# A change to a kernel

A Trainium2 kernel in raw Bass. Each change is traced through the code before it is run; then its result is given, and at the end why.

## The inputs

From the reference program:

~~~python
D_MODEL = 1024
BATCH = 1
SEQ = 1024
DEPTH = 1
DEC_BATCH = 8
DEC_SEQ = 4
PAST_LEN = 1024
PAGE_SIZE = 128
HEAD_DIM = 64
A_HEADS = 8
A_KV_HEADS = 2
A_GROUP = A_HEADS // A_KV_HEADS
IDX_HEADS = 8
IDX_DIM = 64
TOPK_MAX = 256
B_HEADS = 4
N_GROUPS = 3
DILATED_GROUPS = ((128, 1), (512, 4), (2048, 16))
MEM_TOKENS = 256
MEM_HEADS = 4
D_FF = ((8 * D_MODEL // 3 + 255) // 256) * 256
ROPE_THETA = 10000.0
RMS_EPS = 1e-6
BLOCK_Q = 128
A_Q = A_HEADS * HEAD_DIM
A_KV = A_KV_HEADS * HEAD_DIM
IDX_Q = IDX_HEADS * IDX_DIM
B_W = B_HEADS * HEAD_DIM
MEM_W = MEM_HEADS * HEAD_DIM
IN_SPLITS = (A_Q, A_KV, A_KV, IDX_Q, IDX_DIM, IDX_HEADS) + (B_W,) * (3 * N_GROUPS) + (D_MODEL, D_MODEL)
D_IN = sum(IN_SPLITS)
SPLIT_OFFSETS = tuple(int(c) for c in np.cumsum(IN_SPLITS)[:-1])
ATTN_SCALE = HEAD_DIM ** -0.5
IDX_SCALE = (IDX_HEADS * IDX_DIM) ** -0.5
kernel_name = "hybrid_dsa_dilated_gated_decoder_step"
~~~

The reference program's inputs, by name, type and shape:

~~~text
x_prompt: float32 [1, 1024, 1024]
x_sample: float32 [8, 4, 1024]
mem_prompt: float32 [1, 256, 1024]
cache_attn_kv: float32 [1, 80, 128, 2, 2, 64]
cache_idx_k: float32 [1, 80, 128, 64]
cache_win1_kv: float32 [1, 8, 128, 2, 4, 64]
cache_win2_kv: float32 [1, 8, 512, 2, 4, 64]
cache_win3_kv: float32 [1, 8, 1024, 2, 4, 64]
cache_mem_kv: float32 [1, 8, 256, 2, 4, 64]
page_table: int32 [8, 8]
g_mix: float32 [1, 1024]
w_in: float32 [1, 1024, 5704]
w_br_a: float32 [1, 512, 1024]
w_br_b: float32 [1, 256, 1024]
w_out: float32 [1, 1024, 1024]
g_mem: float32 [1, 1024]
w_mem_q: float32 [1, 1024, 256]
w_mem_kv: float32 [1, 1024, 512]
w_mem_o: float32 [1, 256, 1024]
g_ffn: float32 [1, 1024]
w_ffn_in: float32 [1, 1024, 5632]
w_ffn_out: float32 [1, 2816, 1024]
g_final: float32 [1024]
~~~

## The kernel

This version passes the check below. Parts that the changes do not touch are left out, as marked.

~~~python
import numpy as np
import concourse.bass as bass
from concourse import mybir
from contextlib import ExitStack
F32 = mybir.dt.float32
F32R = mybir.dt.float32r
I32 = mybir.dt.int32
ALU = mybir.AluOpType
ACT = mybir.ActivationFunctionType
AX = mybir.AxisListType.X
P = 128
D = 1024
KC = D // P
SEQ = 1024
NT = SEQ // P
# ... lines 16 to 23 left out
HD = 64
AH, AKV = 8, 2
IH = 8
BH = 4
# ... lines 28 to 83 left out
def constants():
    c = {}
    c["ident"] = np.eye(P, dtype=np.float32)
    half = HD // 2
    inv = (10000.0 ** (-np.arange(half) / half)).astype(np.float32)
# ... lines 89 to 106 left out
    c["head_mask"] = np.concatenate([(row[:, None] % AH // 4 == np.arange(AKV)[None]), (row[:, None] % BH == np.arange(BH)[None])],
# ... lines 108 to 123 left out
    def sem(name):
        handles.append(nc.alloc_semaphore(name))
        return handles[-1]
    ctx.callback(lambda: (nc.clear_and_free_semaphores(handles), nc.all_engine_barrier()))
    return sb, ps, sem
def project_and_select(nc, d, sel, spare):
    ctx = ExitStack()
    with ctx:
        sb, ps, sem = alloc(nc, ctx)
# ... lines 133 to 164 left out
        q_exp = gain[:, 0:768].rearrange("p (g h e) -> p g h e", g=3, h=BH)
# ... lines 166 to 170 left out
        hmask = flat_rope[:, 1024:1024 + AKV + BH]
# ... lines 172 to 234 left out
        s_diff = sem("s_diff")
# ... lines 236 to 250 left out
        def unit_rows(g, b):
            c = d["cache_win"][g][b]
            if g == 0:
                return c[0:P, :].unsqueeze(1)
# ... lines 255 to 263 left out
        def stores(s):
# ... lines 265 to 273 left out
            def add(dst, a, b):
                out.append((dst, z[0:r, u, a:b]))
# ... lines 276 to 291 left out
            if kind[0] == "b":
# ... lines 293 to 298 left out
                if not samp and o0 >= 0:
                    dst = d["new_win_prompt"][g]
                    if part == 0:
                        add(dst[o0:o0 + r, 0:128], 256, 384)
                    else:
                        add(dst[o0:o0 + r, 128:512], 0, 384)
# ... lines 305 to 311 left out
        with nc.Block() as block:
            @block.sync
            def _(sp):
# ... lines 315 to 375 left out
                sp.dma_start(pages[:, :], d["page_table"].rearrange("b j -> (b j)").unsqueeze(0)).then_inc(s_pages, 16)
# ... lines 377 to 389 left out
                for u in range(2):
                    sp.dma_start(w_rows[:, u:u + 1], zw[u].unsqueeze(1)).then_inc(s_row, 16)
# ... lines 392 to 413 left out
            def _(act):
# ... lines 415 to 464 left out
                def store(s):
# ... lines 466 to 472 left out
                    for dst, src in stores(s):
                        act.dma_start(dst, src).then_inc(s_store[s % 3], 16)
# ... lines 475 to 524 left out
                def exp_near():
                    act.wait_ge(s_soft, 1)
                    for g in range(3):
                        c, w = P * g, WIN_KEYS[g]
                        act.activation(probs[:, c:c + w], probs[:, c:c + w], ACT.Exp, scale=-1.0, bias=st[:, 2, g:g + 1], accum_out=st[:, 3, g:g + 1])
                        c = 384 + NS * g
                        e = act.activation(probs[:, c:c + NS], probs[:, c:c + NS], ACT.Exp, scale=-1.0, bias=st[:, 2, g:g + 1], accum_out=st[:, 4, g:g + 1])
                    e.then_inc(s_e, 1)
                    act.wait_ge(s_diff, 1)
                    act.activation(st[:, 6, :], st[:, 5, :], ACT.Exp).then_inc(s_w, 1)
# ... lines 535 to 588 left out
                for c in range(2):
                    for half in range(2):
                        r = HD * half
                        act.activation(spare[r:r + HD, NS * c:NS * c + NS], big[r:r + HD, 1, 512 * c + 2 * c + half:512 * c + P:BH], ACT.Copy)
            @block.gpsimd
            def _(pool):
                def split_lo(n, j):
# ... lines 596 to 598 left out
                    pool.tensor_tensor(w_lo[:, n % 2, 4 * j:4 * j + 4, 0:w], w_raw[:, f % RAW, :, 0:w],
                                       w_hi[:, n % 2, 4 * j:4 * j + 4, 0:w].bitcast(F32), ALU.subtract).then_inc(s_wlo, 1)
                done = [0]
                def rotate(s):
# ... lines 603 to 611 left out
                    cos = rope[:, i, 0:HD].unsqueeze(1).broadcast_to([P, nh, HD])
                    nsin = rope[:, i, HD:HD + 32].unsqueeze(1).broadcast_to([P, nh, 32])
                    psin = rope[:, i, HD + 32:2 * HD].unsqueeze(1).broadcast_to([P, nh, 32])
# ... lines 615 to 635 left out
                def products(u):
# ... lines 637 to 642 left out
                    if g == 0:
                        k = k.broadcast_to([w, DS, 256])
# ... lines 645 to 666 left out
            def _(dve):
                own = [0]
                def chain(ins):
                    own[0] += 1
                    ins.then_inc(s_dve, 1)
                    dve.wait_ge(s_dve, own[0])
# ... lines 673 to 676 left out
                def normed(i):
                    r0, r = rows(i)
                    dve.wait_ge(s_sqrt, i + 1)
                    chain(dve.reciprocal(stat[0:r, i, 0:1], stat[0:r, i, 1:2]))
                    dve.scalar_tensor_tensor(out=x_in[0:r, i % 2, :], in0=x_in[0:r, i % 2, :], scalar=stat[0:r, i, 0:1],
                                             in1=gain[0:r, :], op0=ALU.mult, op1=ALU.mult).then_inc(s_xn, 1)
                def lo_norm(i):
                    r0, r = rows(i)
                    dve.wait_ge(s_nhi, i + 1)
                    for u in range(2):
                        a = dve.tensor_tensor(n_lo[:, 4 * u:4 * u + 4, r0:r0 + r],
                                              big[:, i % 2, 512 * u:512 * u + 512].rearrange("p (k c) -> p k c", c=P)[:, :, 0:r],
                                              n_hi[:, 4 * u:4 * u + 4, r0:r0 + r].bitcast(F32), ALU.subtract)
# ... lines 690 to 703 left out
                def weigh(p):
# ... lines 705 to 716 left out
                    if hp == IH // 2 - 1:
                        diag = sel[:, SEL_OFF[i] + i * P:SEL_OFF[i] + (i + 1) * P]
                        dve.wait_ge(s_acc, 2 * p + 2)
                        chain(dve.tensor_tensor(diag, diag, tri[:, :], ALU.add))
# ... lines 721 to 751 left out
                chain(dve.tensor_tensor(new, new, new_idx[:, :], ALU.add))
                for rnd in range(ROUNDS - len(WIN_UNITS)):
                    best(("s", 3, 2), rnd)
                for u, (g, b) in enumerate(WIN_UNITS):
# ... lines 756 to 760 left out
                    if u == 6:
                        dve.wait_ge(s_new, 16 * 11)
                        for h in range(BH):
# ... lines 764 to 773 left out
                chain(t)
                dve.tensor_tensor(st[:, 2, :], st[:, 0, :], st[:, 1, :], ALU.min).then_inc(s_soft, 1)
                dve.wait_ge(s_soft, 1)
                chain(dve.tensor_reduce(st[:, 7, 0:1], st[:, 2, :], AX, ALU.min))
                dve.tensor_tensor(st[:, 5, :], st[:, 7, 0:1].broadcast_to([P, 3]), st[:, 2, :], ALU.subtract).then_inc(s_diff, 1)
                dve.wait_ge(s_e, 1)
                chain(dve.tensor_tensor(st[:, 8, :], st[:, 3, :], st[:, 4, :], ALU.add))
                dve.wait_ge(s_w, 1)
                chain(dve.tensor_tensor(st[:, 9, :], st[:, 8, :], st[:, 6, :], ALU.mult))
                chain(dve.tensor_reduce(st[:, 7, 1:2], st[:, 9, :], AX, ALU.add))
                chain(dve.reciprocal(st[:, 7, 2:3], st[:, 7, 1:2]))
                chain(dve.tensor_scalar(st[:, 10, :], st[:, 6, :], st[:, 7, 2:3], None, ALU.mult))
# ... lines 786 to 792 left out
            def _(pe):
# ... lines 794 to 929 left out
                def read_values(u):
                    g, b = WIN_UNITS[u]
                    w, reads = WIN_KEYS[g], DS * BH // WIN_RES[g]
# ... lines 933 to 937 left out
                    for t in range(WIN_RES[g]):
                        col = b * DS * BH + t * BH
# ... lines 940 to 973 left out
BR, OR = 7, 5
PAGED = 6
OBW = 264
# ... lines 977 to 986 left out
def attend_window(nc, d, m_in, w_raw):
    ctx = ExitStack()
    with ctx:
        sb, ps, sem = alloc(nc, ctx)
# ... lines 991 to 994 left out
        ob_row = sb("ob_row", [P, OR, OBW])
# ... lines 996 to 1019 left out
        def width(j):
            return BH * (2 * P if has_prev(*B_JOBS[j]) else P)
# ... lines 1022 to 1025 left out
        with nc.Block() as block:
# ... lines 1027 to 1042 left out
            def _(act):
# ... lines 1044 to 1048 left out
                def exp(j):
                    act.wait_ge(s_sm, j + 1)
                    u, w = j % 3, width(j) // BH
                    for h in range(BH):
                        e = act.activation(probs[:, u, h * w:(h + 1) * w], probs[:, u, h * w:(h + 1) * w], ACT.Exp, scale=-1.0,
                                           bias=ob_row[:, j % OR, 256 + h:257 + h], accum_out=ob_row[:, j % OR, 260 + h:261 + h])
# ... lines 1055 to 1060 left out
                def take_block(j):
                    g, u = B_JOBS[j]
                    act.wait_ge(s_pv, j + 1)
                    act.activation(ob_row[:, j % OR, 0:256], p_o[:, 0:256], ACT.Copy).then_inc(s_oev, 1)
                    act.wait_ge(s_oev, j + 1)
                    act.wait_ge(s_exp, j + 1)
                    for p0, dst in block_rows(d["o_b"][g], g, u):
                        act.dma_start(dst, ob_row[p0:p0 + dst.shape[0], j % OR, :]).then_inc(s_ob[j % OR], 16)
# ... lines 1069 to 1078 left out
            def _(dve):
                def soft(j):
# ... lines 1081 to 1087 left out
                    w = width(j) // BH
                    m0 = 2 * P if a == 2 else (0 if has_prev(a, b) else P)
                    for h in range(BH):
                        c = h % 2 * 512 + h // 2 * w
                        t = dve.tensor_tensor_reduce(out=probs[:, u, h * w:(h + 1) * w], in0=p_s[:, j % 2, c:c + w],
                                                     in1=masks[:, m0:m0 + w], scale=-ATT_SCALE, scalar=3.0e38,
                                                     op0=ALU.add, op1=ALU.min, accum_out=ob_row[:, j % OR, 256 + h:257 + h])
# ... lines 1095 to 1110 left out
            def _(pe):
# ... lines 1112 to 1118 left out
                def logits(j):
# ... lines 1120 to 1124 left out
                    for h in range(BH):
# ... lines 1126 to 1141 left out
                def values(j):
# ... lines 1143 to 1150 left out
                    for h in range(BH):
# ... lines 1152 to 1201 left out
def attend_sparse(nc, d, sel, oa, kv_pages, early):
    ctx = ExitStack()
    with ctx:
        sb, ps, sem = alloc(nc, ctx)
# ... lines 1206 to 1260 left out
        with nc.Block() as block:
            @block.sync
            def _(sp):
# ... lines 1264 to 1280 left out
                sp.dma_start(pages[:, :], d["page_table"].rearrange("b j -> (b j)").unsqueeze(0)).then_inc(s_pages, 16)
# ... lines 1282 to 1297 left out
            def _(act):
# ... lines 1299 to 1322 left out
                def exp(k):
# ... lines 1324 to 1326 left out
                    act.activation(e_t[:, k % 4, :], p_s[:, k % 2, :], ACT.Exp, scale=ATT_SCALE).then_inc(s_exp, 1)
# ... lines 1328 to 1346 left out
            def _(pool):
# ... lines 1348 to 1352 left out
                def keep_window(g, b):
                    dst = d["new_win_sample"][g]
                    keep = dst.shape[1] - DS
                    have = d["cache_win"][g].shape[1]
                    pool.dma_start(dst[b, 0:keep, :], d["cache_win"][g][b, have - keep:have, :]).then_inc(s_win, 16)
# ... lines 1358 to 1372 left out
            def _(dve):
                done = [0]
                def take(t):
# ... lines 1376 to 1381 left out
                    if kind == "t":
# ... lines 1383 to 1385 left out
                        dve.reciprocal(rden[:, u, :].unsqueeze(2), src[:, :, HD:HD + 1]).then_inc(s_rd, 1)
                        done[0] += 1
                        dve.wait_ge(s_rd, done[0])
                        dve.tensor_tensor(o_row[:, u, :].rearrange("p (h e) -> p h e", h=4), src[:, :, 0:HD],
                                          rden[:, u, :].unsqueeze(2).broadcast_to([P, 4, HD]), ALU.mult).then_inc(s_tD, 1)
                        return
                    if kind == "n":
                        dve.tensor_tensor(q_m[HD:HD + AH, i % 3, :, :], p_t[HD:HD + AH, n % 2, 0:P].unsqueeze(1).broadcast_to([AH, AH, P]),
                                          ident[HD:HD + AH, HD:HD + AH].unsqueeze(2).broadcast_to([AH, AH, P]), ALU.mult).then_inc(s_tD, 1)
                        return
                    dve.wait_ge(s_tA, TAKEN_A[n])
                    if kind == "q":
                        lo = q_st[HD:P, i % 3, 4 * c:4 * c + 4, :]
                        dve.tensor_tensor(lo, src[HD:P, :, :], lo.bitcast(F32), ALU.subtract).then_inc(s_tD, 1)
                    elif kind == "k":
                        x = slice(i * P, (i + 1) * P)
                        dve.tensor_tensor(k_lo[0:HD, :, x], src[0:HD, 0:2, :], k_hi[0:HD, :, x].bitcast(F32), ALU.subtract).then_inc(s_tD, 1)
                    else:
                        x = slice(i * P, (i + 1) * P)
                        dve.tensor_tensor(oa[1][:, 2 * c:2 * c + 2, x], src[:, 0:2, :], oa[0][:, 2 * c:2 * c + 2, x].bitcast(F32),
                                          ALU.subtract).then_inc(s_tD, 1)
# ... lines 1407 to 1432 left out
            def _(pe):
# ... lines 1434 to 1472 left out
                        pe.wait_ge(s_tD, TAKEN_D[TURN_AT[("k", i, 0)]])
                    for c in range((i + 4) // 4):
                        x = MAX_AT[(i, h, c)]
                        w = min(512, n - 512 * c)
                        if x >= 2:
                            pe.wait_ge(s_mxD, x - 1)
                        pe.matmul(p_m[:, x % 2, 0:w], q_st[:, i % 3, h, :], k_hi[:, h // 4, 512 * c:512 * c + w], start=True, stop=True).then_inc(s_mx, 1)
                def scores(k):
                    i, g, c = UNITS[k]
                    if k == UNITS_TO[i]:
                        pe.wait_ge(s_tA, ready_A(i))
                        pe.wait_ge(s_tD, ready_D(i))
                        pe.wait_ge(s_qm, 2 * (i + 1))
                    if k >= 2:
                        pe.wait_ge(s_exp, k - 1)
                    out = p_s[:, k % 2, :]
                    x = slice(c * P, (c + 1) * P)
                    m = pe.matmul(out, k_hi[:, g, x], q_st[:, i % 3, 4 * g:4 * g + 4, :], start=True, stop=False)
                    m = pe.matmul(out, k_lo[0:HD + AH, g, x], q_m[0:HD + AH, i % 3, 4 * g:4 * g + 4, :], start=False, stop=not masked(i, c))
                    if masked(i, c):
                        mask = bias_t[:, i % 2, c, :] if i in SEL_TILES else tri_t[:, :]
                        m = pe.matmul(out, ident_r[:, :], mask.unsqueeze(1).broadcast_to([P, 4, P]), start=False, stop=True)
                    m.then_inc(s_sc, 1)
                def values(k):
                    i, g, c = UNITS[k]
                    n = 2 * i + g
                    pe.wait_ge(s_exp, k + 1)
                    if c == 0:
                        pe.wait_ge(s_v[i % 2], 16 * (i // 2 + 1))
                        if i >= 1:
                            pe.wait_ge(s_v[(i - 1) % 2], 16 * ((i - 1) // 2 + 1))
                        if n >= 2:
                            pe.wait_ge(s_oT, n - 1)
                    pe.matmul(p_o[0:HD + 1, n % 2, :], v_ext[:, c, g, :], e_t[:, k % 4, :], start=(c == 0), stop=(c == i)).then_inc(s_pv, 1)
                pe.wait_ge(s_const, 32)
                pe.wait_ge(s_set, 1)
                pe.wait_ge(s_idr, 1)
                pe.wait_ge(s_first, 1)
                for t in FIRST_AUX:
                    if t[0] == "max":
                        maxes(t[1], t[2])
                    else:
                        turn(t)
                for k in range(len(AUX)):
                    if k < NU:
                        scores(k)
                    for t in AUX[k]:
                        if t[0] == "max":
                            maxes(t[1], t[2])
                        else:
                            turn(t)
                    if 0 <= k - 2 < NU:
                        values(k - 2)
def attend_sample_a(nc, d, sel, oa, ob, kv_pages, spare, early):
    ctx = ExitStack()
    with ctx:
        sb, ps, sem = alloc(nc, ctx)
        ident, hmask, row_exp, q_row, k_new, v_new, pages = (early[x] for x in ("ident", "hmask", "row_exp", "q_row", "k_new", "v_new", "pages"))
        cb = sb("cb", [P, 3, NT, OBW])
        low = sb("low", [P, NT, 2, BH])
        ex = sb("ex", [P, 3, NT, BH])
        tot = sb("tot", [P, 3, NT, BH])
        ob_row = sb("ob_row3", [P, NT, 256])
        term = sb("term3", [P, NT, 256])
        q_exp = sb("q_exp", [P, 2, P])
        q_t = sb("q_t", [P, 2, P])
        k_t = sb("k_t", [P, 2, PAST])
        k_newt = sb("k_newt", [P, NS])
        kv_late = sb("kv_late", [P, DB - PAGED, NPG, 2 * P])
        probs = sb("probs3", [P, 9 * P])
        probs_t = sb("probs_t3", [P, 9, P])
        st = sb("st3", [P, 2, 6])
        o_half = sb("o_half", [P, 2, 2, HD])
        o_row = sb("o_row3", [NS, 512])
        p_x = ps("p_x3", [P, 2, 512])
        p_s = ps("p_s3", [P, 2, 512])
# ... lines 1549 to 1560 stand in the diff
        s_qexp = sem("b_qexp")
        s_pad = sem("b_pad")
        s_qt = sem("b_qt")
        s_qtev = sem("b_qtev")
        s_kt = sem("b_kt")
        s_ktev = sem("b_ktev")
        s_qk = sem("b_qk")
        s_sm = sem("b_sm")
        s_exp = sem("b_exp")
        s_pt = sem("b_pt")
        s_ptev = sem("b_ptev")
        s_pv = sem("b_pv")
        s_oh = sem("b_oh")
        s_ost = sem("b_ost")
        s_orow = sem("b_orow")
        s_ot = sem("b_ot")
        s_ohi = sem("b_ohi")
# ... lines 1578 to 1588 stand in the diff
                    sp.dma_start(kv_late[:, b, q % NPG, :], d["cache_attn_kv"][bass.ds(pg, 1), :, :].rearrange("a p c -> (a p) c")).then_inc(s_kv[b], 16)
                os_rows = d["o_s"].rearrange("r c -> (r c)").rearrange("(u p e) -> u p e", u=2, e=HD)
                for u in range(2):
                    sp.wait_ge(s_oh, u + 1)
                    sp.dma_start(os_rows[u], o_half[:, u, 1, :]).then_inc(s_ost, 16)
                sp.wait_ge(s_ost, 32)
                sp.dma_start(o_row[:, :], d["o_s"]).then_inc(s_orow, 16)
# ... lines 1596 to 1603 stand in the diff
                def keys(b):
                    if b >= 2:
                        act.wait_ge(s_qk, b - 1)
                    for c in range(2):
                        act.wait_ge(s_kt, 2 * b + c + 1)
                        act.activation(k_t[:, b % 2, 512 * c:512 * c + 512], p_x[:, c, :], ACT.Copy).then_inc(s_ktev, 1)
                def rest_high(i):
                    act.wait_ge(s_ct, i + 1)
                    act.activation(ob[0][:, :, i * P:(i + 1) * P], p_t[:, i % 2, 0:256].rearrange("p (a c) -> p a c", a=2), ACT.Copy).then_inc(s_chi, 1)
                def weights(u):
                    act.wait_ge(s_sm, u + 1)
                    act.activation(probs[:, 0:NKS], probs[:, 0:NKS], ACT.Exp, scale=-1.0, bias=st[:, u, 0:1],
                                   accum_out=st[:, u, 1:2]).then_inc(s_exp, 1)
                    for c in range(3):
                        w = min(4, 9 - 4 * c)
# ... lines 1619 to 1627 stand in the diff
                for i in range(2 * BETWEEN, NT):
                    rest_high(i)
                act.wait_ge(s_ot, 1)
                act.activation(oa[0][:, :, SEQ:T], p_n[:, 0:4 * NS].rearrange("p (a c) -> p a c", a=4), ACT.Copy).then_inc(s_ohi, 1)
# ... lines 1632 to 1637 stand in the diff
                def chain(ins):
                    own[0] += 1
                    ins.then_inc(s_dv, 1)
                    dve.wait_ge(s_dv, own[0])
                for u in range(2):
# ... lines 1643 to 1665 stand in the diff
                        dve.wait_ge(s_pt, 3)
                    dve.tensor_scalar(probs[:, 0:PAST].rearrange("p (a c) -> p a c", a=2), p_s[:, :, :], -ATT_SCALE, None, ALU.mult)
                    chain(dve.tensor_scalar(probs[:, PAST:NKS], p_n[:, 0:NS], -ATT_SCALE, None, ALU.mult))
                    dve.tensor_reduce(st[:, u, 0:1], probs[:, 0:NKS], AX, ALU.min).then_inc(s_sm, 1)
                def out(u):
                    dve.wait_ge(s_exp, u + 1)
                    chain(dve.reciprocal(st[:, u, 2:3], st[:, u, 1:2]))
                    chain(dve.tensor_scalar(st[:, u, 3:5], hmask[:, 0:2], st[:, u, 2:3], None, ALU.mult))
                    dve.wait_ge(s_pv, 4 * u + 4)
# ... lines 1675 to 1689 stand in the diff
                                      ob[0][:, :, i * P:(i + 1) * P].bitcast(F32), ALU.subtract).then_inc(s_clo, 1)
                for u in range(2):
                    soft(u)
                    for i in range(BETWEEN * u, BETWEEN * (u + 1)):
                        rest_low(i)
                    out(u)
                for i in range(2 * BETWEEN, NT):
                    rest_low(i)
                dve.wait_ge(s_obs, 1)
                dve.tensor_tensor(ob[1][:, :, SEQ:T], spare[:, 0:2 * NS].rearrange("p (c r) -> p c r", c=2), ob[0][:, :, SEQ:T].bitcast(F32), ALU.subtract)
                dve.wait_ge(s_ohi, 1)
                dve.tensor_tensor(oa[1][:, :, SEQ:T], p_n[:, 0:4 * NS].rearrange("p (a c) -> p a c", a=4),
                                  oa[0][:, :, SEQ:T].bitcast(F32), ALU.subtract)
            @block.tensor
            def _(pe):
                pe.wait_ge(s_pad, 1)
                pe.wait_ge(s_qexp, 1)
                for u in range(2):
                    pe.transpose(p_x[:, 0, u * P:(u + 1) * P], q_exp[:, u, :], ident[:, :])
                pe.transpose(p_x[:, 1, 0:NS], k_new[:, :], ident[0:NS, 0:NS]).then_inc(s_qt, 1)
                def kv_of(b):
                    return kv_pages[:, b, :, :] if b < PAGED else kv_late[:, b - PAGED, :, :]
                def turn_half(b, c):
                    if b >= PAGED and c == 0:
                        pe.wait_ge(s_kv[b - PAGED], 16 * NPG)
                    if b:
                        pe.wait_ge(s_ktev, 2 * b + c - 1)
                    else:
                        pe.wait_ge(s_qtev, 1)
                    for j in range(4):
                        t = pe.transpose(p_x[:, c, j * P:(j + 1) * P], kv_of(b)[:, 4 * c + j, 0:P], ident[:, :])
                    t.then_inc(s_kt, 1)
                def score_half(b, c):
                    u, r = b // 4, 32 * (b % 4)
                    pe.wait_ge(s_ktev, 2 * b + c + 1)
                    m = pe.matmul(p_s[r:r + 32, c, :], q_t[:, u, r:r + 32], k_t[:, b % 2, 512 * c:512 * c + 512], start=False, stop=True,
                                  skip_group_check=True)
                    if c:
                        m.then_inc(s_qk, 1)
                def bias_and_new(u):
                    if u:
                        pe.wait_ge(s_sm, 1)
                    bias = sel[0:NS, SEL_OFF["s"]:SEL_OFF["s"] + NKS]
                    for c in range(2):
                        pe.matmul(p_s[:, c, :], row_exp[:, u, :], bias[:, 512 * c:512 * c + 512], start=True, stop=False, skip_group_check=True)
# ... lines 1735 to 1742 stand in the diff
                    if i >= BETWEEN:
                        pe.wait_ge(s_ptev, 3 if i < 2 * BETWEEN else 6)
                    for c in range(2):
                        t = pe.transpose(p_t[:, i % 2, c * P:(c + 1) * P], ob_row[:, i, c * P:(c + 1) * P], ident[:, :])
                    t.then_inc(s_ct, 1)
                def values(u):
                    for c in range(3):
                        pe.wait_ge(s_exp, u + 1)
                        if c == 0:
                            pe.wait_ge(s_chi, BETWEEN * (u + 1))
                            pe.wait_ge(s_clo, BETWEEN * (u + 1))
                        if c == 2:
                            pe.wait_ge(s_ptev, 3 * u + 1)
                        for k in range(4 * c, min(4 * c + 4, 9)):
                            t = pe.transpose(p_t[:, c % 2, k % 4 * P:(k % 4 + 1) * P], probs[:, k * P:(k + 1) * P], ident[:, :])
                        t.then_inc(s_pt, 1)
                    pe.wait_ge(s_ptev, 3 * u + 3)
                    if u:
                        pe.wait_ge(s_oh, u)
                    for b in range(4):
                        r = 32 * b
                        for k in range(9):
                            v = kv_of(4 * u + b)[:, k, P:2 * P] if k < NPG else v_new[:, :]
                            m = pe.matmul(p_o[r:r + 32, 0:P], probs_t[:, k, r:r + 32], v, start=(k == 0), stop=(k == 8))
                        m.then_inc(s_pv, 1)
                turn_half(0, 0)
                turn_half(0, 1)
                for u in range(2):
                    bias_and_new(u)
                    for b in range(4 * u, 4 * u + 4):
                        for c in range(2):
                            if b + 1 < DB:
                                turn_half(b + 1, c)
                            score_half(b, c)
                    for i in range(BETWEEN * u, BETWEEN * (u + 1)):
                        turn_rows(i)
                    values(u)
                for i in range(2 * BETWEEN, NT):
                    turn_rows(i)
                pe.wait_ge(s_orow, 16)
                pe.wait_ge(s_sm, 2)
                for c in range(4):
                    t = pe.transpose(p_n[:, c * NS:(c + 1) * NS], o_row[:, c * P:(c + 1) * P], ident[0:NS, 0:NS])
                t.then_inc(s_ot, 1)
def mem_project(nc, d, km_t, vm, m_in, w_raw):
    ctx = ExitStack()
    with ctx:
        sb, ps, sem = alloc(nc, ctx)
        ident = sb("ident5", [P, P])
        m_hi = sb("m_hi", [P, KC, 2 * P], F32R)
        m_lo = sb("m_lo", [P, KC, 2 * P], F32R)
        w_hi = sb("w_hi5", [P, KC, 512], F32R)
        w_lo = sb("w_lo5", [P, KC, 512], F32R)
        k_row = sb("k_row5", [P, 2, 256])
        p_m = ps("p_m", [P, 4, 512])
        p_z = ps("p_z5", [P, 2, 512])
        p_k = ps("p_k5", [P, 512])
        s_in = sem("m_in_s")
        s_t = sem("m_t")
        s_hi = sem("m_hi_s")
        s_lo = sem("m_lo_s")
        s_whi = sem("m_whi")
        s_wlo = sem("m_wlo")
        s_z = sem("m_z")
        s_ev = sem("m_ev")
        s_kt = sem("m_kt")
        s_ktev = sem("m_ktev")
        s_out = sem("m_out")
        with nc.Block() as block:
            @block.sync
            def _(sp):
                sp.dma_start(ident[:, :], d["ident"]).then_inc(s_in, 16)
                for i in range(2):
                    sp.wait_ge(s_ev, 2 * i + 2)
                    sp.dma_start(d["new_mem_kv"][i * P:(i + 1) * P, 0:256], k_row[:, i, :]).then_inc(s_out, 16)
                    sp.dma_start(d["new_mem_kv"][i * P:(i + 1) * P, 256:512], vm[:, i, :]).then_inc(s_out, 16)
# ... lines 1819 to 1834 left out
            def _(dve):
                for u in range(2):
                    dve.wait_ge(s_whi, u + 1)
                    dve.tensor_tensor(w_lo[:, 4 * u:4 * u + 4, :], w_raw[:, 4 * u:4 * u + 4, :], w_hi[:, 4 * u:4 * u + 4, :].bitcast(F32), ALU.subtract).then_inc(s_wlo, 1)
                dve.wait_ge(s_hi, 1)
                for q in range(4):
                    a = dve.tensor_tensor(m_lo[:, 2 * q:2 * q + 2, :].rearrange("p k c -> p (k c)"), p_m[:, q, :],
                                          m_hi[:, 2 * q:2 * q + 2, :].rearrange("p k c -> p (k c)").bitcast(F32), ALU.subtract)
# ... lines 1843 to 1862 left out
class InverseRoot:
# ... lines 1864 to 1871 left out
    def tensor_wide(self, pe):
        pe.wait_ge(self.s_col, 1)
        for i in range(TILES):
# ... lines 1875 to 1877 left out
            m = pe.transpose(self.p_inv[i // 4 % 2][:, i % 4 * P:i % 4 * P + r], self.st[0:r, 2, i:i + 1].broadcast_to([r, P]), self.ident[0:r, 0:r])
            if i % 4 == 3 or i == NT:
                m.then_inc(self.s_wide, 1)
    def vector(self, dve):
# ... lines 1882 to 1886 left out
        dve.reciprocal(self.st[:, 2, 0:NT], self.st[:, 1, 0:NT])
        dve.reciprocal(self.st[0:NS, 2, NT:TILES], self.st[0:NS, 1, NT:TILES]).then_inc(self.s_col, 1)
# ... lines 1889 to 1897 left out
def merge(nc, d, oa, ob, h_t, n, inv, w_first, gains):
    ctx = ExitStack()
    with ctx:
        sb, ps, sem = alloc(nc, ctx)
# ... lines 1902 to 1935 left out
        with nc.Block() as block:
            @block.sync
            def _(sp):
                sp.dma_start(ident[:, :], d["ident"]).then_inc(s_const, 16)
                def load_w(m):
# ... lines 1941 to 1943 left out
                    if m < KC:
                        cols = slice(m * P, (m + 1) * P)
                        sp.dma_start(w_raw[:, m % 2, 0:4, :], d["w_br_a"][0, :, cols].rearrange("(k p) c -> p k c", p=P)).then_inc(s_w[m % 2], 16)
                        sp.dma_start(w_raw[:, m % 2, 4:6, :], d["w_br_b"][0, :, cols].rearrange("(k p) c -> p k c", p=P)).then_inc(s_w[m % 2], 16)
                    else:
                        cols = slice((m - KC) * P, (m - KC + 1) * P)
# ... lines 1950 to 2022 left out
            def _(dve):
                def split_lo(m):
                    dve.wait_ge(s_whi, m + 1)
                    k = 6 if m < KC else KC
                    dve.tensor_tensor(w_lo[:, m % 2, 0:k, :], w_raw[:, m % 2, 0:k, :], w_hi[:, m % 2, 0:k, :].bitcast(F32), ALU.subtract).then_inc(s_wlo, 1)
                def y_low(s):
                    m, t = steps[s]
                    dve.wait_ge(s_yhi, s + 1)
                    dve.tensor_tensor(n[1][:, m, t * THIRD:(t + 1) * THIRD], prod[:, s % 2, 0, :],
                                      n[0][:, m, t * THIRD:(t + 1) * THIRD].bitcast(F32), ALU.subtract).then_inc(s_ylo, 1)
# ... lines 2033 to 2061 left out
            def _(pe):
# ... lines 2063 to 2072 left out
                for s, (m, t) in enumerate(steps):
# ... lines 2074 to 2083 left out
                    c = slice(t * THIRD, (t + 1) * THIRD)
# ... lines 2085 to 2093 left out
def attend_mem(nc, d, km_t, vm, h_t, n, inv_in, inv_out, w_first, gains):
    ctx = ExitStack()
    with ctx:
        sb, ps, sem = alloc(nc, ctx)
# ... lines 2098 to 2107 left out
        top = sb("top7", [P, 2, BH])
        den = sb("den7", [P, 4, BH])
        rden = sb("rden7", [P, 2, BH])
# ... lines 2111 to 2175 left out
        with nc.Block() as block:
# ... lines 2177 to 2195 left out
            def _(act):
# ... lines 2197 to 2202 left out
                def high(t):
                    x = slice(t * THIRD, (t + 1) * THIRD)
# ... lines 2205 to 2222 left out
                act.activation(probs_s[:, :], p_x[:, 256:512], ACT.Exp, scale=ATT_SCALE, bias=st[:, 1:2], accum_out=st[:, 2:3]).then_inc(s_se, 1)
                for it in range(LAST):
# ... lines 2225 to 2231 left out
                    if 0 <= i < NT:
# ... lines 2233 to 2235 left out
                        for h in range(BH):
                            e = act.activation(probs[:, i % 2, h * 256:(h + 1) * 256], p_s[:, i % 2 * 2 + h % 2, h // 2 * 256:h // 2 * 256 + 256], ACT.Exp,
# ... lines 2238 to 2248 left out
                for c in range(2):
                    for half in range(2):
                        r = HD * half
                        e = act.activation(om[0][r:r + HD, c, SEQ:T], p_o[r:r + HD, c * P + 2 * c + half:(c + 1) * P:BH], ACT.Copy)
                e.then_inc(s_shi, 1)
                for s, (m, t) in enumerate(outs):
                    act.wait_ge(s_h, s + 1)
                    x = slice(t * THIRD, (t + 1) * THIRD)
# ... lines 2257 to 2279 left out
            def _(dve):
                def split_lo(f):
                    u = f % 2
                    dve.wait_ge(s_whi, f + 1)
                    dve.tensor_tensor(w_lo[:, D * u:D * u + D], w_raw[:, D * u:D * u + D], w_hi[:, D * u:D * u + D].bitcast(F32), ALU.subtract).then_inc(s_wlo, 1)
                def low(t):
                    x = slice(t * THIRD, (t + 1) * THIRD)
                    for k in range(KC):
# ... lines 2288 to 2290 left out
                        dve.scalar_tensor_tensor(out=n[1][:, k, x], in0=h_t[:, k, x], scalar=gains[:, 0, k:k + 1], in1=n[0][:, k, x].bitcast(F32),
                                                 op0=ALU.mult, op1=ALU.subtract).then_inc(s_lo, 1)
                def queries(s):
                    t, c = s // 2, s % 2
                    x = slice(t * THIRD, (t + 1) * THIRD)
# ... lines 2296 to 2299 left out
                low(0)
                root.vector(dve)
                low(1)
                low(2)
# ... lines 2304 to 2307 left out
                for c in range(2):
                    for half in range(2):
                        r = HD * half
                        e = dve.tensor_copy(q_bd[r:r + HD, c, 2 * c + half:P:BH], qm_t[r:r + HD, c, SEQ:T])
# ... lines 2312 to 2317 left out
                dve.reciprocal(st[:, 3:4], st[:, 2:3]).then_inc(s_srd, 1)
                dve.wait_ge(s_srd, 1)
                dve.tensor_scalar(probs_s[:, :], probs_s[:, :], st[:, 3:4], None, ALU.mult).then_inc(s_spn, 1)
                for it in range(LAST):
                    i = it - 3
                    if 0 <= i < NT:
                        dve.wait_ge(s_pv, i + 1)
                        dve.reciprocal(den[:, i % 4, :], den[:, i % 4, :]).then_inc(s_rd, 1)
# ... lines 2326 to 2328 left out
                        dve.tensor_tensor(om_row[:, i % 2, :].rearrange("p (h e) -> p h e", h=BH), p_o[:, 0:256].rearrange("p (h e) -> p h e", h=BH),
                                          den[:, i % 4, :].unsqueeze(2).broadcast_to([P, BH, HD]), ALU.mult).then_inc(s_row, 1)
# ... lines 2331 to 2346 left out
                    if 0 <= i < NT:
                        dve.wait_ge(s_ohi, i + 1)
                        dve.tensor_tensor(om[1][:, :, i * P:(i + 1) * P], p_x[:, 0:256].rearrange("p (a c) -> p a c", a=2),
                                          om[0][:, :, i * P:(i + 1) * P].bitcast(F32), ALU.subtract).then_inc(s_olo, 1)
                def next_low(s):
                    m, t = outs[s]
                    x = slice(t * THIRD, (t + 1) * THIRD)
                    dve.wait_ge(s_nhi, s + 1)
                    dve.scalar_tensor_tensor(out=n[1][:, m, x], in0=h_t[:, m, x], scalar=gains[:, 1, m:m + 1], in1=n[0][:, m, x].bitcast(F32),
                                             op0=ALU.mult, op1=ALU.subtract).then_inc(s_nlo, 1)
# ... lines 2357 to 2359 left out
                for c in range(2):
                    for half in range(2):
                        r = HD * half
                        e = dve.tensor_tensor(om[1][r:r + HD, c, SEQ:T], p_o[r:r + HD, c * P + 2 * c + half:(c + 1) * P:BH],
                                              om[0][r:r + HD, c, SEQ:T].bitcast(F32), ALU.subtract)
# ... lines 2365 to 2372 left out
            def _(pe):
                for s in range(NQ):
# ... lines 2375 to 2377 left out
                    for k in range(KC):
# ... lines 2379 to 2382 left out
                        w = slice(k * 256 + c * P, k * 256 + (c + 1) * P)
                        x = slice(t * THIRD, (t + 1) * THIRD)
# ... lines 2385 to 2393 left out
                for b in range(DB + 1):
# ... lines 2395 to 2402 left out
                    if b:
# ... lines 2404 to 2406 left out
                        q = slice(16 * (b - 1), 16 * b)
# ... lines 2408 to 2417 left out
                for it in range(LAST):
                    i = it
                    if i < NT:
                        if i >= 2:
                            pe.wait_ge(s_exp, i - 1)
                        for h in range(BH):
# ... lines 2424 to 2447 left out
                    if 0 <= i < NT:
# ... lines 2449 to 2452 left out
                        for h in range(BH):
# ... lines 2454 to 2474 left out
                for s, (m, t) in enumerate(outs):
                    if s >= 4:
                        pe.wait_ge(s_h, s - 3)
                    x = slice(t * THIRD, (t + 1) * THIRD)
                    for k in range(2):
                        w = slice(k * D + m * P, k * D + (m + 1) * P)
# ... lines 2481 to 2483 left out
def feed_forward(nc, d, h_t, n, inv, w_first, gains):
    ctx = ExitStack()
    with ctx:
        sb, ps, sem = alloc(nc, ctx)
# ... lines 2488 to 2525 left out
        def steps(eng, body):
# ... lines 2527 to 2531 left out
            with eng.Fori(1, PAIRS // 2) as i:
# ... lines 2533 to 2545 left out
        with nc.Block() as block:
# ... lines 2547 to 2616 left out
            def _(dve):
                def split_first():
                    dve.wait_ge(s_half[0], 1)
                    dve.tensor_tensor(g_lo[:, 0, 0, :], g_raw[0][:, 0, :], g_hi[:, 0, 0, :].bitcast(F32), ALU.subtract).then_inc(s_half[1], 1)
                    dve.wait_ge(s_ghi, 1)
                    dve.tensor_tensor(g_lo[:, 0, 1, :], g_raw[0][:, 1, :], g_hi[:, 0, 1, :].bitcast(F32), ALU.subtract).then_inc(s_glo, 1)
                def late_low(m, t):
                    x = slice(t * THIRD, (t + 1) * THIRD)
                    dve.scalar_tensor_tensor(out=n[1][:, m, x], in0=h_t[:, m, x], scalar=gains[:, 1, m:m + 1], in1=n[0][:, m, x].bitcast(F32),
                                             op0=ALU.mult, op1=ALU.subtract).then_inc(s_low, 1)
                def split_gate(f, u):
                    dve.wait_ge(s_ghi, f + 1)
                    dve.tensor_tensor(g_lo[:, u, :, :], g_raw[u][:, :, :], g_hi[:, u, :, :].bitcast(F32), ALU.subtract).then_inc(s_glo, 1)
                def split_out(j):
                    for u in range(2):
                        dve.wait_ge(s_ohi, 2 * j + u + 1)
                        dve.tensor_tensor(o_lo[:, u, :], o_raw[:, u, :], o_hi[:, u, :].bitcast(F32), ALU.subtract).then_inc(s_olo, 1)
# ... lines 2634 to 2640 left out
                def step(j, u, slot):
# ... lines 2642 to 2646 left out
                    for t in range(3):
                        x = slice(t * THIRD, (t + 1) * THIRD)
# ... lines 2649 to 2662 left out
                        dve.tensor_tensor(a_lo[:, slot, t, :], prod[:, (u + t) % 2, :], a_hi[:, slot, t, :].bitcast(F32), ALU.subtract).then_inc(s_alo, 1)
# ... lines 2664 to 2676 left out
                def out_row(i):
                    r = NS if i == NT else P
                    dve.wait_ge(s_root, i + 1)
                    dve.reciprocal(stat[0:r, i, 3:4], stat[0:r, i, 2:3]).then_inc(s_inv, 1)
# ... lines 2681 to 2695 left out
            def _(pe):
                def gate_up(j, u):
                    f = 2 * j + u
                    if first(j, u):
                        for half in s_half:
                            pe.wait_ge(half, 1)
# ... lines 2702 to 2704 left out
                    for t in range(3):
# ... lines 2706 to 2709 left out
                        for e in range(2):
# ... lines 2711 to 2713 left out
                            for k in range(KC):
                                w = slice(k * P, (k + 1) * P)
# ... lines 2716 to 2724 left out
                def out(j, parity, order):
# ... lines 2726 to 2728 left out
                    for q, (m, t) in enumerate(order):
                        if not (pair_is(j, 0) and q < 2):
                            pe.wait_ge(s_h, OUTS * j + q - 1)
                        w = slice(m * P, (m + 1) * P)
# ... lines 2733 to 2754 left out
def run_phases(nc, d):
    with ExitStack() as outer:
        def on(stack, name, shape, dt=F32, side="left"):
            return stack.enter_context(nc.sbuf_tensor(name, shape, dt, side=side))
        with ExitStack() as mixers:
            with ExitStack() as choice:
# ... lines 2761 to 2773 left out
                early = {x: on(choice, f"{x}_early", shape, side="right") for x, shape in
                         (("ident", [P, P]), ("hmask", [P, AKV + BH]), ("row_exp", [NS, 2, P]), ("q_row", [P, 2, HD]), ("k_new", [NS, P]), ("v_new", [P, P]))}
# ... lines 2776 to 2792 left out
_OUTS = [("y_prompt", (1, SEQ, D)), ("y_sample", (DB, DS, D)), ("new_kv_prompt", (1, 1, SEQ, 2, AKV, HD)),
         ("new_idx_k_prompt", (1, 1, SEQ, HD)), ("new_win1_prompt", (1, 1, 128, 2, BH, HD)),
         ("new_win2_prompt", (1, 1, 512, 2, BH, HD)), ("new_win3_prompt", (1, 1, SEQ, 2, BH, HD)),
         ("new_mem_kv_prompt", (1, 1, MEMT, 2, BH, HD)), ("new_kv_sample", (1, DB, DS, 2, AKV, HD)),
         ("new_idx_k_sample", (1, DB, DS, HD)), ("new_win1_sample", (1, DB, 128, 2, BH, HD)),
         ("new_win2_sample", (1, DB, 512, 2, BH, HD)), ("new_win3_sample", (1, DB, PAST + DS, 2, BH, HD))]
def build(nc, a, o):
# ... lines 2800 to 2823 left out
    d["z_qb"] = [scratch(f"z_qb{g}", (NS, BH * HD)) for g in range(3)]
# ... lines 2825 to 2827 left out
    d["o_b"] = [scratch(f"o_b{g}", (SEQ, 264)) for g in range(3)]
# ... lines 2829 to 2846 left out
~~~

## The check

Each version is built for the chip and then run in the instruction-level simulator with its race detector on. The run must end, and the outputs must be finite and agree with the reference within bounds. A version can fail by a data race, a semaphore race, a deadlock, NaN or inf, wrong values, a read of memory that it has not written, or a refusal by the build. The simulator fills memory that was never written with NaN and refuses most reads of bytes that still belong to an earlier tile.

## Change 1, to the kernel above

~~~diff
--- before.py
+++ after.py
@@ -1549,12 +1549,14 @@
         p_n = ps("p_n3", [P, 512])
         p_o = ps("p_o3", [P, 512])
         p_t = ps("p_t3", [P, 2, 512])
-        s_cb = sem("b_cb")
+        s_cb = [sem(f"b_cb{u}") for u in range(2)]
         s_kv = [sem(f"b_kv{b}") for b in range(DB - PAGED)]
         s_dv = sem("b_dv")
         s_diff = sem("b_diff")
         s_ex = sem("b_ex")
-        s_obrow = sem("b_obrow")
+        s_obrow = [sem(f"b_obrow{u}") for u in range(2)]
+        s_share = sem("b_share")
+        s_gp = sem("b_gp")
         s_ct = sem("b_ct")
         s_chi = sem("b_chi")
         s_clo = sem("b_clo")
@@ -1578,11 +1580,18 @@
         s_olo = sem("b_olo")
         s_obs = sem("b_obs")
         BETWEEN = 2
+        HALF = NT // 2
+        def weighted(eng, g, dst, half):
+            n = cb[:, g, :, 0:256].rearrange("p i (h e) -> p i h e", h=BH)
+            return [eng.tensor_tensor(dst[:, i, :].rearrange("p (h e) -> p h e", h=BH), n[:, i, :, :],
+                                      ex[:, g, i, :].unsqueeze(2).broadcast_to([P, BH, HD]), ALU.mult) for i in range(HALF * half, HALF * (half + 1))][-1]
         with nc.Block() as block:
             @block.sync
             def _(sp):
-                for g in range(3):
-                    sp.dma_start(cb[:, g, :, :], d["o_b"][g].rearrange("(i p) c -> p i c", p=P)).then_inc(s_cb, 16)
+                for half in range(2):
+                    x = slice(HALF * half, HALF * (half + 1))
+                    for g in range(3):
+                        sp.dma_start(cb[:, g, x, :], d["o_b"][g].rearrange("(i p) c -> p i c", p=P)[:, x, :]).then_inc(s_cb[half], 16)
                 for q in range(PAGED * NPG, DB * NPG):
                     pg = sp.value_load(pages[0:1, q:q + 1], min_val=0, max_val=d["n_phys"] - 1)
                     b = q // NPG - PAGED
@@ -1596,8 +1605,6 @@
             @block.scalar
             def _(act):
                 act.activation(ob[0][:, :, SEQ:T], spare[:, 0:2 * NS].rearrange("p (c r) -> p c r", c=2), ACT.Copy).then_inc(s_obs, 1)
-                act.wait_ge(s_diff, 1)
-                act.activation(ex[:, :, :, :], ex[:, :, :, :], ACT.Exp).then_inc(s_ex, 1)
                 act.wait_ge(s_qt, 1)
                 act.activation(q_t[:, :, :], p_x[:, 0, 0:2 * P].rearrange("p (u c) -> p u c", u=2), ACT.Copy)
                 act.activation(k_newt[:, :], p_x[:, 1, 0:NS], ACT.Copy).then_inc(s_qtev, 1)
@@ -1619,9 +1626,15 @@
                         act.wait_ge(s_pt, 3 * u + c + 1)
                         act.activation(probs_t[:, 4 * c:4 * c + w, :], p_t[:, c % 2, 0:w * P].rearrange("p (a c) -> p a c", c=P),
                                        ACT.Copy).then_inc(s_ptev, 1)
+                def shares(half):
+                    x = slice(HALF * half, HALF * (half + 1))
+                    act.wait_ge(s_diff, half + 1)
+                    act.activation(ex[:, :, x, :], ex[:, :, x, :], ACT.Exp).then_inc(s_ex, 1)
                 for u in range(2):
                     for b in (range(5) if u == 0 else range(5, DB)):
                         keys(b)
+                        if b in (1, 2):
+                            shares(b - 1)
                     for i in range(BETWEEN * u, BETWEEN * (u + 1)):
                         rest_high(i)
                     weights(u)
@@ -1632,6 +1645,16 @@
             @block.gpsimd
             def _(pool):
                 pool.memset(probs[:, NKS:9 * P], 0.0).then_inc(s_pad, 1)
+                x = slice(HALF, NT)
+                pool.wait_ge(s_share, 2)
+                weighted(pool, 0, ob_row, 1)
+                weighted(pool, 1, term, 1).then_inc(s_gp, 1)
+                pool.wait_ge(s_gp, 1)
+                pool.tensor_tensor(ob_row[:, x, :], ob_row[:, x, :], term[:, x, :], ALU.add).then_inc(s_gp, 1)
+                pool.wait_ge(s_gp, 2)
+                weighted(pool, 2, term, 1).then_inc(s_gp, 1)
+                pool.wait_ge(s_gp, 3)
+                pool.tensor_tensor(ob_row[:, x, :], ob_row[:, x, :], term[:, x, :], ALU.add).then_inc(s_obrow[1], 1)
             @block.vector
             def _(dve):
                 own = [0]
@@ -1643,23 +1666,25 @@
                     for g in range(AKV):
                         q = dve.tensor_scalar(q_exp[:, u, g * HD:(g + 1) * HD], q_row[:, u, :], hmask[:, g:g + 1], None, ALU.mult)
                 q.then_inc(s_qexp, 1)
-                dve.wait_ge(s_cb, 48)
-                nm = [cb[:, g, :, 256:260] for g in range(3)]
-                chain(dve.tensor_tensor(low[:, :, 0, :], nm[0], nm[1], ALU.min))
-                chain(dve.tensor_tensor(low[:, :, 1, :], low[:, :, 0, :], nm[2], ALU.min))
-                for g in range(3):
-                    t = dve.tensor_tensor(ex[:, g, :, :], low[:, :, 1, :], nm[g], ALU.subtract)
-                t.then_inc(s_diff, 1)
-                dve.wait_ge(s_ex, 1)
-                for g in range(3):
-                    t = dve.tensor_tensor(tot[:, g, :, :], ex[:, g, :, :], cb[:, g, :, 260:264], ALU.mult)
-                chain(t)
-                chain(dve.tensor_tensor(tot[:, 0, :, :], tot[:, 0, :, :], tot[:, 1, :, :], ALU.add))
-                chain(dve.tensor_tensor(tot[:, 0, :, :], tot[:, 0, :, :], tot[:, 2, :, :], ALU.add))
-                chain(dve.reciprocal(tot[:, 1, :, :], tot[:, 0, :, :]))
-                for g in range(3):
-                    t = dve.tensor_tensor(ex[:, g, :, :], ex[:, g, :, :], tot[:, 1, :, :], ALU.mult)
-                chain(t)
+                def shares(half):
+                    x = slice(HALF * half, HALF * (half + 1))
+                    dve.wait_ge(s_cb[half], 48)
+                    nm = [cb[:, g, x, 256:260] for g in range(3)]
+                    chain(dve.tensor_tensor(low[:, x, 0, :], nm[0], nm[1], ALU.min))
+                    chain(dve.tensor_tensor(low[:, x, 1, :], low[:, x, 0, :], nm[2], ALU.min))
+                    for g in range(3):
+                        t = dve.tensor_tensor(ex[:, g, x, :], low[:, x, 1, :], nm[g], ALU.subtract)
+                    t.then_inc(s_diff, 1)
+                    dve.wait_ge(s_ex, half + 1)
+                    for g in range(3):
+                        t = dve.tensor_tensor(tot[:, g, x, :], ex[:, g, x, :], cb[:, g, x, 260:264], ALU.mult)
+                    chain(t)
+                    chain(dve.tensor_tensor(tot[:, 0, x, :], tot[:, 0, x, :], tot[:, 1, x, :], ALU.add))
+                    chain(dve.tensor_tensor(tot[:, 0, x, :], tot[:, 0, x, :], tot[:, 2, x, :], ALU.add))
+                    chain(dve.reciprocal(tot[:, 1, x, :], tot[:, 0, x, :]))
+                    for g in range(3):
+                        t = dve.tensor_tensor(ex[:, g, x, :], ex[:, g, x, :], tot[:, 1, x, :], ALU.mult)
+                    t.then_inc(s_share, 1)
                 def soft(u):
                     dve.wait_ge(s_qk, 4 * u + 4)
                     if u:
@@ -1675,15 +1700,14 @@
                     chain(dve.tensor_scalar(o_half[:, u, 0, :], p_o[:, 0:HD], st[:, u, 3:4], None, ALU.mult))
                     dve.scalar_tensor_tensor(out=o_half[:, u, 1, :], in0=p_o[:, HD:P], scalar=st[:, u, 4:5], in1=o_half[:, u, 0, :],
                                              op0=ALU.mult, op1=ALU.add).then_inc(s_oh, 1)
-                def weighted(g, dst):
-                    n = cb[:, g, :, 0:256].rearrange("p i (h e) -> p i h e", h=BH)
-                    return [dve.tensor_tensor(dst[:, i, :].rearrange("p (h e) -> p h e", h=BH), n[:, i, :, :],
-                                              ex[:, g, i, :].unsqueeze(2).broadcast_to([P, BH, HD]), ALU.mult) for i in range(NT)][-1]
-                weighted(0, ob_row)
-                chain(weighted(1, term))
-                chain(dve.tensor_tensor(ob_row[:, :, :], ob_row[:, :, :], term[:, :, :], ALU.add))
-                chain(weighted(2, term))
-                dve.tensor_tensor(ob_row[:, :, :], ob_row[:, :, :], term[:, :, :], ALU.add).then_inc(s_obrow, 1)
+                shares(0)
+                dve.wait_ge(s_share, 1)
+                weighted(dve, 0, ob_row, 0)
+                chain(weighted(dve, 1, term, 0))
+                chain(dve.tensor_tensor(ob_row[:, 0:HALF, :], ob_row[:, 0:HALF, :], term[:, 0:HALF, :], ALU.add))
+                chain(weighted(dve, 2, term, 0))
+                dve.tensor_tensor(ob_row[:, 0:HALF, :], ob_row[:, 0:HALF, :], term[:, 0:HALF, :], ALU.add).then_inc(s_obrow[0], 1)
+                shares(1)
                 def rest_low(i):
                     dve.wait_ge(s_chi, i + 1)
                     dve.tensor_tensor(ob[1][:, :, i * P:(i + 1) * P], p_t[:, i % 2, 0:256].rearrange("p (a c) -> p a c", a=2),
@@ -1735,8 +1759,8 @@
                     pe.matmul(p_n[:, 0:NS], row_exp[:, u, :], bias[:, PAST:NKS], start=True, stop=False, skip_group_check=True)
                     pe.matmul(p_n[:, 0:NS], q_t[:, u, :], k_newt[:, :], start=False, stop=True, skip_group_check=True)
                 def turn_rows(i):
-                    if i == 0:
-                        pe.wait_ge(s_obrow, 1)
+                    if i % HALF == 0:
+                        pe.wait_ge(s_obrow[i // HALF], 1)
                     if i >= 2:
                         pe.wait_ge(s_chi, i - 1)
                         pe.wait_ge(s_clo, i - 1)
~~~

### Trace

1. The diff, hunk by hunk.
- Semaphores: `s_cb` and `s_obrow` become lists of two; `s_share` and `s_gp` are new.
- Helpers: `HALF = NT // 2` = 4, and `weighted(eng, g, dst, half)` covers four row tiles on a given engine.
- Sync: the loads of `cb` become six, three per half, each half on its own `s_cb[half]`.
- Scalar: the single Exp over `ex` goes away. `shares(half)` does half of it, after `keys(1)` and `keys(2)`.
- GpSimd: after the memset of `probs`, it combines row tiles 4..7 of `ob_row` and `term`.
- Vector: the share arithmetic is halved (`low`, `ex`, `tot`, slices 0:4 and 4:8), ending in `s_share`. Its combine covers tiles 0..3 only.
- Tensor: `turn_rows` waits on `s_obrow[i // HALF]` at i = 0 and i = 4.

2. Loads. For half 0, `x` is 0:4. The destination `cb[:, g, x, :]` is [128, 4, 264] and the source `d["o_b"][g].rearrange(...)[:, x, :]` is [128, 4, 264]. Half 1 covers 4:8, so all eight tiles are written. Each semaphore receives 3 × 16 = 48, and the wait is `dve.wait_ge(s_cb[half], 48)`. Could completions of half 1 fill the count of half 0? No: the halves have different semaphores. Within one half the wait asks for the whole total, so no partial mixture of the three DMAs can meet it. The Trainium skill's DMA page warns about a wait for less than all in-flight increments on a shared semaphore; that case does not arise here.

3. Vector `shares(0)`. `low[:, 0:4, 0, :]` is the min of two [128, 4, 4] slices of `cb`, chained; the second min is chained too. Three subtracts then write `ex[:, g, 0:4, :]`, and the last raises `s_diff` to 1. All three complete before that value, since the PSUM page of the Trainium skill gives VectorE a strict FIFO queue and an engine-attached increment fires on completion. `dve.wait_ge(s_ex, 1)` follows, then three products into `tot`, chained, two chained adds, a chained reciprocal, and three in-place products on `ex`, the last raising `s_share` to 1.
The old `chain(t)` at that place is gone. Does the next reader still wait? Half 0 is read only after `dve.wait_ge(s_share, 1)`, so yes. After `shares(1)` Vector has no wait on `s_share` = 2, and goes to `soft(0)`, which touches `probs`, `p_s`, `p_n` and `st` and none of `ex`. The reader of that half is GpSimd, with `pool.wait_ge(s_share, 2)`.

4. Scalar. `shares(0)` waits `s_diff` ≥ 1 and does Exp in place on `ex[:, :, 0:4, :]`, shape [128, 3, 4, 4], raising `s_ex` to 1; `shares(1)` waits for 2 and raises `s_ex` to 2. The calls: u = 0 runs b = 0..4, hits b = 1 and b = 2 once each; u = 1 runs b = 5..7 and calls neither. Both counts match Vector's `half + 1`. Vector issues the subtracts of half 1 only after passing `s_ex` ≥ 1, so increments and waits alternate, each with one incrementing engine.

5. Is there a cycle now that Exp stands behind `keys(1)` and `keys(2)`? Vector blocks in `shares(0)` until Scalar passes `keys(1)`. `keys(1)` needs `s_kt` ≥ 4. Tensor gets there through `s_pad` (the first GpSimd instruction), `s_qexp` (Vector, before `shares(0)`), `s_qtev` (Scalar, before `keys(0)`), then `turn_half(0, *)`, `bias_and_new(0)`, and `turn_half(1, 0)`, which waits `s_ktev` ≥ 1, and `turn_half(1, 1)`, which waits for 2; both come from `keys(0)`. `bias_and_new(0)` skips its `s_sm` wait, as u = 0. No Vector progress past `s_qexp` is needed.
`keys(2)` needs `s_qk` ≥ 1, from `score_half(0, 1)` with `s_ktev` ≥ 2, and `s_kt` 5 and 6, from `turn_half(2, *)` with `s_ktev` ≥ 3 and 4, which `keys(1)` gives. Scalar does `shares(0)` between, waiting on Vector, which needs only `s_cb[0]`. The Sync loads stand first in their queue and wait on nothing. So `shares(1)` on Scalar is reached; Vector reaches its own after half 0's combine, which waits on no other engine. No cycle here.

6. Onward from there. Vector goes to `soft(0)`: `s_qk` ≥ 4, given by batches 0..3 on Tensor, with `keys(3)` and `keys(4)` after `shares(1)`. Tensor then runs `turn_rows(0)`, waiting `s_obrow[0]`, already raised before `shares(1)`. Scalar does `rest_high(0)` and `rest_high(1)`, then `weights(0)`, which needs `s_sm` from `soft(0)`. `values(0)` needs `s_chi` and `s_clo` of 2, the latter from `rest_low` after `soft(0)`. No wait closes a loop. For u = 1, tiles 2 and 3 lie in half 0 and need no new wait. At i = 4, in the last loop, 4 % 4 = 0 and `s_obrow[1]` is awaited; i = 5..7 follow on the same queue.

7. GpSimd combine. `weighted(pool, 0, ob_row, 1)` is four products on tiles 4..7, unwaited; `weighted(pool, 1, term, 1)` four more, the last raising `s_gp` to 1. Does `s_gp` ≥ 1 also cover the four into `ob_row`? The Trainium skill's GPSIMD page warns that consecutive Pool instructions are no barrier between cores, yet an instruction completes only when all eight cores have signalled, and the Tensor page gives per-core strict FIFO. The eighth instruction complete on each core therefore means the first seven are done. These operands also stay in their own partitions, so no core reads another's output.
The add into `ob_row[:, 4:8, :]` raises `s_gp` to 2. `pool.wait_ge(s_gp, 2)` orders the overwrite of `term` after that read. The third product group raises it to 3; the wait for 3 precedes the last add, which raises `s_obrow[1]`. Three values, three waits, one engine: no ambiguity.

8. What GpSimd reads. `ex` half 1: after `s_share` ≥ 2, raised by the last in-place product. `cb` half 1: GpSimd does not wait on `s_cb[1]` itself; Vector waited 48 there before issuing the work that ended in `s_share` = 2, so the order carries over. No PSUM operand appears: `ob_row`, `term`, `cb` and `ex` are all `sb` tensors in float32. Shapes: out and `n` are [128, 4, 64], and the share is [128, 4] broadcast to [128, 4, 64] with a zero step in the free dimension. Partition starts are all 0. Mult and add are ordinary elementwise operations there.

9. Overlap between engines. Vector uses `ob_row` and `term` at tiles 0:4, GpSimd at 4:8; Vector works on both halves of `ex`, `tot` and `low`. Scalar's Exp on `ex` half 1 comes after Vector's reads of `ex` half 0, by its wait for `s_diff` ≥ 2. The bytes differ too: per group 16 floats against the next 16. Contention of Vector and GpSimd for the shared ports only blocks one of them, by the SBUF page of the Trainium skill; values stand.
Vector's half-0 combine: `chain(weighted(dve, 1, term, 0))` covers the earlier products by FIFO, the add is chained before `term` is overwritten, and the second group is chained before the last add.

10. Names, space and values. `weighted` closes over `cb`, `ex`, `P`, `HALF`, defined before the block; both `shares` are defined before their calls. No SBUF or PSUM tensor is added, and four semaphores more is small. The last increments of `s_share`, `s_gp` and `s_obrow[1]` are consumed by GpSimd and Tensor. Arithmetic per element is the same sequence as before, now per half.

11. Weighing. No race, cycle, unwritten read or illegal operand came out. The riskiest new access is GpSimd's read of `cb` and `ex` tiles 4..7, closed by `pool.wait_ge(s_share, 2)` behind Vector's `s_cb[1]` wait; next is Tensor's read of `ob_row` tile 4, closed by `s_obrow[1]`. The forecast is that the version passes.

Verdict before the run: it passes the check (chance of passing: 92 in 100).

### Result

The version passed the check. It also gave the right result on a Trainium2 chip.

## Why change 1 passed

A near version failed with a semaphore race:

~~~text
SemaphoreRace: DVE (I-13343) waits for semaphore $100 b_cb >= 48, which can be met by SP (I-12997) (incremented it to 16), SP (I-12998) (incremented it to 32), SP (I-12999) (incremented it to 48) and also by SP (I-13000) (incremented it to 64), SP (I-13001) (incremented it to 80), SP (I-13002) (incremented it to 96): on hardware the wait may pass after either.
~~~

From that version to this one:

~~~diff
--- before.py
+++ after.py
@@ -1550,5 +1550,5 @@
         p_o = ps("p_o3", [P, 512])
         p_t = ps("p_t3", [P, 2, 512])
-        s_cb = sem("b_cb")
+        s_cb = [sem(f"b_cb{u}") for u in range(2)]
         s_kv = [sem(f"b_kv{b}") for b in range(DB - PAGED)]
         s_dv = sem("b_dv")
@@ -1592,5 +1592,5 @@
                     x = slice(HALF * half, HALF * (half + 1))
                     for g in range(3):
-                        sp.dma_start(cb[:, g, x, :], d["o_b"][g].rearrange("(i p) c -> p i c", p=P)[:, x, :]).then_inc(s_cb, 16)
+                        sp.dma_start(cb[:, g, x, :], d["o_b"][g].rearrange("(i p) c -> p i c", p=P)[:, x, :]).then_inc(s_cb[half], 16)
                 for q in range(PAGED * NPG, DB * NPG):
                     pg = sp.value_load(pages[0:1, q:q + 1], min_val=0, max_val=d["n_phys"] - 1)
@@ -1669,5 +1669,5 @@
                 def shares(half):
                     x = slice(HALF * half, HALF * (half + 1))
-                    dve.wait_ge(s_cb, 48 * (half + 1))
+                    dve.wait_ge(s_cb[half], 48)
                     nm = [cb[:, g, x, 256:260] for g in range(3)]
                     chain(dve.tensor_tensor(low[:, x, 0, :], nm[0], nm[1], ALU.min))
~~~

The riskiest spot is Vector's first read of `cb`, `nm = [cb[:, g, x, 256:260] for g in range(3)]`, now made while six loads are queued instead of three. It is kept right by `.then_inc(s_cb[half], 16)` with `dve.wait_ge(s_cb[half], 48)`: three loads of 16 make 48, the semaphore's whole total, so nothing else can meet the wait.

The near version put all six on one `s_cb` and waited `48 * (half + 1)`. Its message names the fault: DVE (I-13343) waits for `b_cb >= 48`, which I-12997 to I-12999 (to 16, 32, 48) can meet, and also I-13000 to I-13002 (to 64, 80, 96). The deciding rule is stated by the message and by the Trainium skill's DMA page: loads in flight together finish independently, so early completions of later loads can fill a shared count. Its second wait, 96, was the whole total and is not the one named.

GpSimd's half is held by `pool.wait_ge(s_share, 2)`, behind Vector's wait on the second semaphore; Tensor's by `pe.wait_ge(s_obrow[i // HALF], 1)`. The near version on a chip: not run.

The trace in hindsight. The forecast was right. Step 2 decided it: it asked whether half 1's completions could fill half 0's count and closed the question on separate semaphores with 48 as each total, which is exactly what the near version lacked. Recounted: 3 × 16 = 48; `turn_half(2, 0)` and `turn_half(2, 1)` wait `s_ktev` for 3 and 4, which `keys(1)` reaches; `s_gp` goes 1, 2, 3 with a wait for each; semaphores grow from two to six, so four more. Step 5's absence of a cycle and step 7's ordering of the Pool products fit both the simulator pass and the right result on the chip. No deciding step rested on left-out lines.

To carry over. When a group of DMA loads is split into parts awaited separately, it is enough that each partial wait asks for the whole total of its own semaphore, or that every later increment is ordered after the wait or after the increments it counts; on a shared one the increments of later loads ordered after neither may be able to meet the earlier wait.
